# A change to a kernel

A Trainium2 kernel in raw Bass. Each change is traced through the code before it is run; then its result is given, and at the end why.

## The inputs

From the reference program:

~~~python
D_MODEL = 1024
BATCH = 1
SEQ = 2048
DEPTH = 1
GRID_W = 64
CTX_LEN = 256
N_BRANCH = 4
BR_W = D_MODEL // 4
HEAD_DIM = 64
N_HEADS = BR_W // HEAD_DIM
CHUNK = 128
NA_ROWS = 8
NA_COLS = 16
LORA_W = 64
LORA_A = 64
RW_IN = 3 * BR_W + LORA_W + LORA_A
POOL_WINDOWS = (2, 4, 8, 16)
EPS = 1e-6
GN_EPS = 64e-5
IN_COLS = 10 * BR_W + RW_IN + N_BRANCH * D_MODEL
SEGMENTS = (("gm_u", BR_W), ("gm_v", BR_W), ("gm_g", BR_W),
            ("na_q", BR_W), ("na_k", BR_W), ("na_v", BR_W), ("na_g", BR_W),
            ("rw_in", RW_IN), ("rw_g", BR_W),
            ("pl_p", BR_W), ("pl_g", BR_W),
            ("merge", N_BRANCH * D_MODEL))
kernel_name = "hybrid_gmlp_natten_rwkv7_pool_dit"
_drawn_inputs = setup_inputs
def setup_inputs(seed: int = 0) -> dict:
    key = jax.random.key(seed)
    ks = jax.random.split(key, 32)
    f32 = jnp.float32
    def nrm(k, shape, s):
        return jax.random.normal(k, shape, f32) * s
    L, D, H, N = DEPTH, D_MODEL, N_HEADS, HEAD_DIM
    return {
        "x": nrm(ks[0], (BATCH, SEQ, D), 1.0),
        "c": nrm(ks[1], (BATCH, D), 1.0),
        "ctx": nrm(ks[2], (BATCH, CTX_LEN, D), 1.0),
        "c_ctx": nrm(ks[3], (D,), 1.0),
        "ada_w": nrm(ks[4], (L, D, 3 * D), 0.5 * D ** -0.5),
        "ada_b": nrm(ks[5], (L, 3 * D), 0.02),
        "norm_g": 1.0 + nrm(ks[6], (L, D), 0.05),
        "w_in": nrm(ks[7], (L, D, IN_COLS), D ** -0.5),
        "gm_ln_g": 1.0 + nrm(ks[8], (L, H, N), 0.05),
        "gm_ln_b": nrm(ks[9], (L, H, N), 0.02),
        "gm_ws": nrm(ks[10], (L, H, CHUNK, CHUNK), CHUNK ** -0.5),
        "gm_bs": 1.0 + nrm(ks[11], (L, H, CHUNK), 0.05),
        "na_rpb": nrm(ks[12], (L, H, 2 * NA_ROWS - 1, 2 * NA_COLS - 1), 0.1),
        "rw_mu": jax.random.uniform(ks[13], (L, RW_IN), f32, 0.0, 1.0),
        "rw_w0": jax.random.uniform(ks[14], (L, 2, BR_W), f32, -6.0, -1.0),
        "rw_w2": nrm(ks[15], (L, 2, LORA_W, BR_W), 0.1),
        "rw_a0": nrm(ks[16], (L, 2, BR_W), 0.1),
        "rw_a2": nrm(ks[17], (L, 2, LORA_A, BR_W), 0.1),
        "rw_kk": 0.85 + nrm(ks[18], (L, BR_W), 0.05),
        "rw_ka": 1.0 + nrm(ks[19], (L, BR_W), 0.05),
        "rw_rk": nrm(ks[20], (L, H, N), 0.1),
        "rw_gn_g": 1.0 + nrm(ks[21], (L, BR_W), 0.05),
        "rw_gn_b": nrm(ks[22], (L, BR_W), 0.02),
        "pl_w": nrm(ks[23], (L, H, N, N), N ** -0.5),
        "pl_scale": 1.0 + nrm(ks[24], (L, BR_W), 0.1),
        "w_br": nrm(ks[25], (L, N_BRANCH, BR_W, D), BR_W ** -0.5),
        "w_out": nrm(ks[26], (L, D, D), D ** -0.5),
        "final_g": 1.0 + nrm(ks[27], (D,), 0.05),
    }
def setup_inputs(seed=0):
    import zlib
    import numpy as np
    out = dict(_drawn_inputs(seed))
    spreads = {}
    factors = {'ctx': 3.475,
     'c_ctx': 2.74,
     'ada_b': 3.502,
     'norm_g': 3.258,
     'gm_ln_g': 22.473,
     'gm_ln_b': 50.59,
     'gm_bs': 21.47,
     'na_rpb': 200.0,
     'rw_w2': 6.31,
     'rw_a0': 8.0,
     'rw_kk': 199.707,
     'rw_ka': 4.63,
     'rw_gn_g': 51.897,
     'rw_gn_b': 200.0,
     'pl_scale': 16.559}
    for name, (base, spread) in spreads.items():
        noise = np.random.default_rng([zlib.crc32(name.encode()), seed]).standard_normal(out[name].shape)
        drawn = base * np.exp(spread * noise) if base else spread * noise
        out[name] = __import__('jax').numpy.asarray(drawn.astype(out[name].dtype))
    for name, factor in factors.items():
        out[name] = (out[name] * factor).astype(out[name].dtype)
    return out
~~~

## The kernel

This version passes the check below. Parts that the changes do not touch are left out, as marked.

~~~python
import numpy as np
import concourse.bass as bass
from concourse import mybir
from contextlib import ExitStack
F32 = mybir.dt.float32
F32R = mybir.dt.float32r
ALU = mybir.AluOpType
ACT = mybir.ActivationFunctionType
AX = mybir.AxisListType
P = 128
D = 1024
KT = D // P
CTX = 256
SEQ = 2048
NT = CTX + SEQ
BLK = 512
NB = SEQ // BLK
BR = 256
CH = 64
# ... lines 20 to 29 left out
class Signal:
# ... lines 31 to 34 left out
    def mark(self, ins, inc=1):
        ins.then_inc(self.sem, inc)
# ... lines 37 to 41 left out
def front_stage(nc, t, s):
# ... lines 43 to 51 left out
    with ExitStack() as ctx:
# ... lines 53 to 64 left out
        ch, cl = sb("h_ctx_hi", [P, 3, 4, CTX], F32R), sb("h_ctx_lo", [P, 3, 4, CTX], F32R)
# ... lines 66 to 68 left out
        part = xr[:, 0:2, :].rearrange("p a (b t) -> p (a b) t", t=BLK)
        zc = part[:, 3, :].rearrange("p (c t) -> p c t", c=2)
        late, t2 = xr[:, 2, :], xr[:, 2:4, :].rearrange("p a (b t) -> p (a b) t", t=BLK)
        rows = zs[:, 1, :]
        ps = ctx.enter_context(nc.psum_tensor("proj_ps", [P, 8, BLK], F32))
# ... lines 74 to 92 left out
        V, A, T, G = nc.vector, nc.scalar, nc.tensor, nc.gpsimd
# ... lines 94 to 102 left out
        def _(sp):
            def load_raw(q, at):
                k = slice(0, 4) if q in (A11, A21) else slice(4, 8)
# ... lines 106 to 215 left out
        def _(pool):
            G.memset(s["ones"][:], 1.0).then_inc(ones_ready, 1)
            pool.wait_ge(ones_ready, 1)
            G.affine_select(out=s["ident"][:], in_=s["ones"][:], compare_op=ALU.is_equal, fill=0.0,
                            base=0, pattern=[[-1, P]], channel_multiplier=1).then_inc(ident_ready, 1)
        @block.scalar
        def _(act):
# ... lines 223 to 341 left out
            for i in range(2):
                A.copy(ch[:, i, :, :], craw[:, 4 * i:4 * i + 4, :]).then_inc(c_hi, 1)
# ... lines 344 to 346 left out
            A.copy(ch[:, 2, :, :], craw[:, 0:4, :]).then_inc(c_hi, 1)
# ... lines 348 to 370 left out
        def _(dve):
# ... lines 372 to 389 left out
            def sum_w(turn, n):
# ... lines 391 to 394 left out
                elif n == 1:
                    dve.wait_ge(w_sum, turn * 4 + 1)
                    V.tensor_tensor(raw[:, A11, :, :], raw[:, A21, :, :], raw[:, A11, :, :], ALU.subtract).then_inc(w_sum, 1)
                elif n == 2:
# ... lines 399 to 404 left out
            def evict(turn, n):
                q = {2: Z11, 4: Z22, 5: Z21, 6: Z12}.get(n)
                to = part[:, {0: 0, 1: 1, 3: 2}[n], :] if q is None else zs[:, q, :]
# ... lines 408 to 417 left out
                V.tensor_tensor(to, ps[:, BANK[n], :], part[:, {1: 0, 3: 0, 4: 2, 5: 0, 6: 1}[n], :], ALU.add).then_inc(ev, 1)
# ... lines 419 to 439 left out
            def single(half):
# ... lines 441 to 443 left out
                V.tensor_copy(part[:, 0, :], ps[:, 0, :]).then_inc(ev, 1)
# ... lines 445 to 453 left out
                V.tensor_tensor(zs[:, Z12, :], ps[:, 2, :], part[:, 0, :], ALU.add).then_inc(ev, 4)
# ... lines 455 to 600 left out
            def split_ctx(i):
                dve.wait_ge(c_hi, i + 1)
                V.tensor_tensor(cl[:, i, :, :], craw[:, 4 * (i % 2):4 * (i % 2) + 4, :], ch[:, i, :, :].bitcast(F32), ALU.subtract).then_inc(c_lo, 1)
# ... lines 604 to 616 left out
        def _(pe):
# ... lines 618 to 622 left out
            def mm(out, i, hi, lo, o, first):
                for k in range(4):
                    T.matmul(out, wh[:, i, k, :], hi[:, o, k, :], start=(first and k == 0), stop=False, skip_group_check=not first)
                    T.matmul(out, wh[:, i, k, :], lo[:, o, k, :], start=False, stop=False, skip_group_check=not first)
                    last = T.matmul(out, wl[:, i, k, :], hi[:, o, k, :], start=False, stop=(k == 3), skip_group_check=not first)
                return last
            def product(turn, i, fresh=None, c=None):
# ... lines 630 to 640 left out
                last = mm(ps[:, BANK[i], :], i, hh, hl, i, STARTS[i])
                if c is not None and i in (0, 2, 4, 5):
# ... lines 643 to 646 left out
                    last = mm(ps[:, 3 if i < 4 else 4, 0:CTX], i, ch, cl, {0: 0, 2: 1, 4: 0, 5: 2}[i], i in (0, 4))
# ... lines 648 to 656 left out
            def single(half):
# ... lines 658 to 660 left out
                mm(ps[:, 2, :], 0, hh, hl, T1, True)
                mm(ps[:, 0, :], 0, hh, hl, B11, True).then_inc(p_done, 2)
                mm(ps[:, 2, :], 2, hh, hl, B22, False)
                pe.wait_ge(ev, turn * 7 + 1)
                mm(ps[:, 0, :], 2, hh, hl, B21, False).then_inc(p_done, 5)
# ... lines 666 to 704 left out
class Results:
    def __init__(self, ctx, nc, name, results):
        self.sem = ctx.enter_context(nc.semaphore(name))
        self.at = {r: n + 1 for n, r in enumerate(results)}
# ... lines 709 to 711 left out
    def done(self, ins, result):
        assert self.names[self.n % self.each] == result, (self.names[self.n % self.each], result)
        self.n += 1
        ins.then_inc(self.sem, 1)
    def after(self, eng, turn, result):
        eng.wait_ge(self.sem, turn * self.each + self.at[result])
# ... lines 718 to 720 left out
    def own(self, eng, turn, ins, result):
        self.done(ins, result)
        self.after(eng, turn, result)
class Turns:
    def __init__(self, ctx, nc, name, results, each=None, first=0, leaves_out=((), ())):
        self.sem = ctx.enter_context(nc.semaphore(name))
        self.each, self.first = each or len(results), first
        self.at = {r: n + 1 for n, r in enumerate(results)}
        assert len(self.at) == len(results) <= self.each
        self.made = [[r for r in results if r not in leaves_out[d]] for d in range(2)]
        self.adds, self.n = [], [0, 0]
        for d in range(2):
            ends = [self.at[r] - 1 for r in self.made[d][1:]] + [self.each + self.at[self.made[1 - d][0]] - 1]
            self.adds.append({r: e - self.at[r] + 1 for r, e in zip(self.made[d], ends)})
    def done(self, ins, d, *results):
        for result in results:
            want = self.made[d][self.n[d] % len(self.made[d])]
            assert want == result, (want, result)
            self.n[d] += 1
        ins.then_inc(self.sem, sum(self.adds[d][result] for result in results))
    def after(self, eng, unit, result, back=0):
        k = (self.first - back) * self.each + self.at[result]
        if isinstance(unit, tuple):
            n, d = unit
            eng.wait_ge(self.sem, n * (2 * self.each) + (d * self.each + k))
        else:
            eng.wait_ge(self.sem, unit + (k - self.each))
    def own(self, eng, unit, ins, result):
        self.done(ins, unit[1], result)
        self.after(eng, unit, result)
NC_ALL = NT // CH
RB = 256
LEVELS = (1, 2, 4, 8, 16, 32)
DECAY = -float(np.exp(-0.5))
def recurrence_local_stage(nc, t, s, chain):
    with ExitStack() as ctx:
# ... lines 757 to 765 left out
        nx, ny, nt, rx = sb("kk_norm_sq", [P, 8]), sb("kk_norm_inv", [P, 8]), sb("kk_norm_step", [P, 8]), sb("kk_norm_rows", [P, 8, CH])
        AR, Rk = sb("a_r_hat", [P, 2, 2, RB]), sb("r_hat_kept", [P, 2, 2, RB])
        Bh, Kh = sb("b_hat", [P, 2, RB]), sb("k_hat", [P, 2, RB])
        Vt = sb("v_rows", [P, 2, 2 * P])
        Bt, Kt = sb("b_rows", [P, 2, 2 * P]), sb("k_rows", [P, 2, 2 * P])
        MB, MR, MK = sb("m_b", [P, 2, 2, 2, CH]), sb("m_r", [P, 2, 2, 2, CH]), sb("m_k", [P, 2, 2, 2, 2, CH])
        X0 = sb("inv_first", [P, 2, 2, 2, CH])
        X, Z, G = (sb(n, [P, 2, 2, 2, CH]) for n in ("inv", "inv_t", "inv_g"))
        WI, W = sb("w_in_rows", [P, 2, 2, 2, P]), sb("w_rows", [P, 2, 2, 2, P])
# ... lines 775 to 786 left out
        ps = ctx.enter_context(nc.psum_tensor("rw_ps", [P, 8, BLK], F32))
# ... lines 788 to 793 left out
        prep_v = Turns(ctx, nc, "prep_vector", [f"mix{j}" for j in mixes] + ["lw", "L", "Lx", "inc", "ksq"] + newton
                       + ["kd", "kds", "bt", "kk", "R", "kka", "A", "K", "B", "bonus"], U,
                       leaves_out=(("Lx", "inc", "kds", "bt", "bonus"), block_v))
        prep_a = Turns(ctx, nc, "prep_scalar", [f"scaled{j}" for j in mixes]
                       + ["th", "tw0", "tw1", "kkr0", "kkr1", "ta0", "ta1", "u0", "u1", "rrk0", "rrk1", "EI", "EN", "tot"], U,
                       leaves_out=((), block_a))
        main_v = Turns(ctx, nc, "main_vector", ["G1.", "P0.", "Q0.", "P1.", "Q1.", "MK.", "G2.", "G3.", "G4.", "G5.", "Ya0.", "Gs0.", "Ya1.", "Gs1."],
                       U, first=1, leaves_out=(("Ya0.", "Ya1."), ()))
        main_a = Turns(ctx, nc, "main_scalar", ["X1.", "Z1.", "X2.", "Z2.", "Bt.", "X3.", "Z3.", "Kt.", "V.", "X4.", "Z4.", "At.", "MV.", "Z5.",
                                                "W0.", "W1.", "Y0.", "Y1."], U, first=1, leaves_out=((), ("V.", "Y0.", "Y1.")))
# ... lines 804 to 811 stand in the diff
        Pst, Qst, tot = chain["P"], chain["Q"], chain["tot"]
        block = ctx.enter_context(nc.Block())
        row = lambda a: a.rearrange("l (m p) -> p (l m)", p=P)
        NBLK = NT // RB
        first_block = lambda n: isinstance(n, int) and n == 0
        def units(eng, prologue, unit):
# ... lines 818 to 820 left out
            with hinted_loop(nc, eng, 1, NBLK - 1) as n:
                unit(n, 0, (n, 1))
                unit(n, 1, (n + 1, 0))
            unit(NBLK - 1, 0, (NBLK - 1, 1))
            unit(NBLK - 1, 1, None)
        @block.sync
        def _(sp):
            def load(n):
                if not first_block(n):
                    sp.wait_ge(nbr_set, n)
                    prep_a.after(sp, (n - 1, 0), "scaled5")
                c0 = 0 if first_block(n) else n * RB + 1
# ... lines 833 to 858 left out
            with hinted_loop(nc, sp, 1, NBLK - 2) as n:
                turn(n, True)
            turn(NBLK - 2, False)
            turn(NBLK - 1, False)
            sp.wait_ge(g_stored, 16 * 2 * NBLK)
            sp.wait_ge(y_stored, 16 * NBLK)
            sp.wait_ge(b_stored, 16 * NBLK)
            sp.wait_ge(pad_out, 16)
        @block.gpsimd
        def _(pool):
            def neighbours(n):
                pool.wait_ge(z_in, n * 16 + 16)
                if not first_block(n):
                    prep_v.after(pool, (n - 1, 0), "mix5")
                nc.gpsimd.tensor_tensor(nbr[:], zin[:, :, 0:RB], zin[:, :, 2:RB + 2], ALU.add).then_inc(nbr_set, 1)
            def prologue():
                nc.gpsimd.memset(pad[:], 0.0).then_inc(pad_set, 1)
                one = s["ones"]
                for h in range(2):
                    rows = slice(h * CH, (h + 1) * CH)
                    masks.step(pool, nc.gpsimd.affine_select(out=i64[rows, :], in_=one[rows, 0:CH], compare_op=ALU.is_equal, fill=0.0, base=0,
                                                             pattern=[[-1, CH]], channel_multiplier=1))
                for h in range(2):
                    rows = slice(h * CH, (h + 1) * CH)
# ... lines 883 to 890 left out
                for v, b in enumerate(LEVELS):
                    n = CH // (2 * b)
                    view = lambda m: m.rearrange("p (n h b) -> p n h b", h=2, b=b)
                    for d in range(2):
                        for h in range(2):
                            rows = slice(h * CH, (h + 1) * CH)
# ... lines 897 to 908 left out
            def unit(n, d, nxt):
# ... lines 910 to 916 left out
                main_p.after(pool, (n, d), "G1.")
                pool.sem_inc(pool_go, 1)
                main_g.done(nc.gpsimd.tensor_copy(tiled(X0[:]), eight(i64[:, :])), d, "X0.")
                if d == 0 and not (isinstance(n, int) and n == NBLK - 1):
# ... lines 921 to 924 left out
                main_p.after(pool, (n, d), "G5.")
# ... lines 926 to 929 left out
        V, A, T = nc.vector, nc.scalar, nc.tensor
        flat = lambda a: a.rearrange("p a b -> p (a b)")
        eights = lambda a: a.rearrange("p q g m t -> p q (g m) t")
# ... lines 933 to 935 left out
        def _(dve):
# ... lines 937 to 940 left out
            consts_set.mark(V.memset(run1[:].rearrange("p a (c j) -> p a c j", j=CH)[:, :, :, 0:1], 0.0))
            dve.wait_ge(masks.sem, 2)
# ... lines 943 to 948 stand in the diff
            consts_set.mark(V.tensor_scalar(hpar[:], par[:, 3:7, :], 0.5, None, ALU.mult))
            consts_set.mark(V.tensor_scalar(hka[:], par[:, 1, :], 0.5, None, ALU.mult))
# ... lines 951 to 961 left out
            def decay(n, d):
                own = lambda ins, name: prep_v.own(dve, (n, d), ins, name)
# ... lines 964 to 970 left out
            def norms(n):
                own = lambda ins, name: prep_v.own(dve, (n, 0), ins, name)
# ... lines 973 to 976 left out
                for i in range(3):
                    own(V.tensor_tensor(nt[:], ny[:], nx[:], ALU.mult), f"n{i}a")
                    own(V.scalar_tensor_tensor(nt[:], nt[:], -0.5, ny[:], ALU.mult, ALU.mult), f"n{i}b")
                    own(V.scalar_tensor_tensor(ny[:], nt[:], 1.5, ny[:], ALU.add, ALU.mult), f"n{i}c")
# ... lines 981 to 988 left out
            def hats(n, d):
                done = lambda ins, name: prep_v.done(ins, d, name)
# ... lines 991 to 994 left out
                if not (first_block(n) and d == 0):
# ... lines 996 to 1000 left out
                done(V.scalar_tensor_tensor(chunks(AR[:, 0, :, :]), chunks(kk[:]), -1.0, padded(d, d), ALU.mult, ALU.mult), "A")
                prep_v.after(dve, (n, d), "kd")
                done(V.tensor_tensor(Kh[:], kd[:, d], EN[:], ALU.mult), "K")
                prep_v.after(dve, (n, d), "kka")
                done(V.scalar_tensor_tensor(Bh[:], kka[:], 0.5, EN[:], ALU.mult, ALU.mult), "B")
            bits = lambda a: a.bitcast(mybir.dt.int32)
            strict_of = lambda d: flat(tri[:, d, :, :]).rearrange("p (o k) -> p o k", o=1).to_broadcast([P, 8, 2 * CH])
            each_of = lambda mask: mask.rearrange("p (o k t) -> p o k t", o=1, k=1).to_broadcast([P, 2, 4, CH])
            pair_of = lambda bank, at: ps[:, bank:bank + 2, at:at + 256].rearrange("p q (k t) -> p q k t", t=CH)
            def first_scores(n, d):
                if not (first_block(n) and d == 0):
                    main_g.after(dve, (n, d), "MB.", back=1)
                head_p.after(dve, (n, d), "SB.")
                dve.sem_inc(dve_go, 1)
                head_v.done(V.copy_predicated(eights(MB[:]), bits(each_of(tri[:, d, 0, :])), pair_of(2, 0)), d, "MB.")
            def later_scores(n, d):
                head_v.done(V.tensor_tensor(eights(MR[:]), pair_of(2, 256), each_of(tri[:, d, 1, :]), ALU.mult), d, "MR.")
            def first_inverse(n, d):
                if not (first_block(n) and d == 0):
                    main_g.after(dve, (n, d), "X0.", back=1)
                head_p.after(dve, (n, d), "SM.")
                dve.sem_inc(dve_go, 1)
                head_v.done(V.copy_predicated(eights(X0[:]), bits(each_of(lev[:, d, 0, :])), pair_of(6, 0)), d, "X0.")
            def prologue():
# ... lines 1025 to 1028 left out
                rates(0, 0)
                hats(0, 0)
                dve.wait_ge(masks.sem, N_MASKS)
# ... lines 1032 to 1044 stand in the diff
                    to = lambda st: st[:, d, bass.ds(n * 4, 4), :, :].rearrange("p (g c) m j -> p g c m j", c=2)[:, :, c, :, :]
                    tt = tot[:, d, bass.ds(n * 4, 4), :].rearrange("p (g c) (m o) -> p g c m o", c=2, o=1)[:, :, c, :, :]
                    eye = i64[:, :].rearrange("p (a b j) -> p a b j", a=1, b=1).to_broadcast([P, 2, 2, CH])
                    done(V.tensor_tensor(to(Pst), pq[:, :, 0, :, :], eye, ALU.add), f"P{c}.")
                    done(V.tensor_tensor(to(Qst), pq[:, :, 1, :, :], tt.to_broadcast([P, 2, 2, CH]), ALU.mult), f"Q{c}.")
            def unit(n, d, nxt):
                done = lambda ins, *names: main_v.done(ins, d, *names)
                for v in range(1, 6):
                    main_p.after(dve, (n, d), f"G{v}.")
                    mask = lev[:, d, v, :].rearrange("p (a b t) -> p a b t", a=1, b=1).to_broadcast([P, 2, 4, CH])
# ... lines 1055 to 1063 stand in the diff
                        done(V.tensor_tensor(MK[:].rearrange("p q g m a t -> p (q g m) (a t)"),
                                             ps[:, 6:8, :].rearrange("p q (k t) -> p (q k) t", t=2 * CH), strict_of(d), ALU.mult), "MK.")
                    if v == 2 and nxt and d:
# ... lines 1067 to 1079 left out
                if d == 0:
                    prep_p.after(dve, (n, 1), "bonus")
                    if not first_block(n):
# ... lines 1083 to 1087 left out
                main_p.after(dve, (n, d), "GY.")
# ... lines 1089 to 1091 left out
                for c in range(2):
# ... lines 1093 to 1096 left out
                    if c == 0 and not (first_block(n) and d == 0):
                        dve.wait_ge(g_stored, (n * 2 + d) * 16)
                    of_chunk = lambda a: a.rearrange("p m (g c t) -> p c g m t", g=2, c=2)[:, c]
# ... lines 1100 to 1106 stand in the diff
            act.dma_start(par[:, 0, :], row(t["rw_kk"])).then_inc(consts_in, 16)
            act.dma_start(par[:, 1, :], row(t["rw_ka"])).then_inc(consts_in, 16)
# ... lines 1109 to 1112 left out
            def scaled(n):
                act.wait_ge(z_in, n * 16 + 16)
                if not first_block(n):
# ... lines 1116 to 1141 left out
            def exps(n, d):
                own = lambda ins, name: prep_a.done(ins, d, name)
# ... lines 1144 to 1159 left out
            def unit(n, d, nxt):
                own = lambda ins, name: main_a.done(ins, d, name)
                def factor(to, name, bank):
                    main_p.after(act, (n, d), name)
                    own(A.copy(to.rearrange("p q g m t -> p q (g m t)"), ps[:, bank:bank + 2, 0:256]), name)
                def rows(to, name, sent):
                    main_p.after(act, (n, d), sent)
# ... lines 1167 to 1169 left out
                factor(X[:], "X1.", 4)
                if nxt and d:
                    tanh_lo(nxt[0])
                factor(Z[:], "Z1.", 0)
                factor(X[:], "X2.", 4)
                if nxt:
                    rate(*nxt, "tw", lw, 0)
                factor(Z[:], "Z2.", 0)
                rows(Bt, "Bt.", "B.")
                if nxt and d:
                    raw_keys(nxt[0])
                factor(X[:], "X3.", 4)
                if nxt:
                    rate(*nxt, "ta", aa, 2)
                factor(Z[:], "Z3.", 0)
                rows(Kt, "Kt.", "K.")
# ... lines 1186 to 1191 left out
                if d == 0:
                    main_p.after(act, (n, d), "V.")
                    own(A.copy(flat(Vt[:]), ps[:, 6, :]), "V.")
                factor(X[:], "X4.", 4)
                factor(Z[:], "Z4.", 0)
                main_p.after(act, (n, d), "A.")
                own(A.copy(eights(WI[:, :, :, :, 0:CH]), ps[:, 6:8, 0:256].rearrange("p q (k t) -> p q k t", t=CH)), "At.")
# ... lines 1199 to 1202 left out
                main_p.after(act, (n, d), "MV.")
                own(A.copy(eights(WI[:, :, :, :, CH:P]), ps[:, 4:6, 0:256].rearrange("p q (k t) -> p q k t", t=CH)), "MV.")
                factor(Z[:], "Z5.", 0)
                for q in range(2):
                    main_p.after(act, (n, d), "W.")
                    own(A.copy(W[:, q].rearrange("p g m t -> p (g m t)"), ps[:, q, :]), f"W{q}.")
                if d == 0:
                    main_p.after(act, (n, 0), "GY.")
                    for c in range(2):
                        if c == 0 and not first_block(n):
# ... lines 1213 to 1217 left out
        def _(pe):
            mm = lambda o, l, r, start=True, stop=True: T.matmul(o, l, r, start=start, stop=stop)
            half = lambda h: slice(h * CH, (h + 1) * CH)
            tok = lambda g, c: slice(g * P + c * CH, g * P + (c + 1) * CH)
# ... lines 1222 to 1224 left out
            def go():
                pe.sem_inc(pe_go, 1)
            def w_lora(u, back):
                prep_a.after(pe, u, "th", back)
                go()
                for p in range(2):
                    last = mm(ps[:, 6, p * RB:(p + 1) * RB], lora[0:CH, p * P:(p + 1) * P], th[:])
                prep_p.done(last, 0, "tw")
            def a_lora(u, back):
                prep_a.after(pe, u, "tw1", back)
                go()
                for p in range(2):
                    last = mm(ps[:, 6, p * RB:(p + 1) * RB], lora[CH:P, p * P:(p + 1) * P], zf[CH:P, 6, :])
                prep_p.done(last, 0, "ta")
            def key_sums(u, back):
                prep_v.after(pe, u, "ksq", back)
                for g in range(2):
                    for p in range(2):
                        at = g * 4 + p * 2
                        last = mm(ps[:, 4, at:at + 2], ksq[:, p, g * P:(g + 1) * P], J[:, 0:P:CH])
                prep_p.done(last, 0, "ks")
            def norm_columns(u, back, *left_out):
                prep_v.after(pe, u, "rx", back)
                go()
# ... lines 1249 to 1253 left out
            def first_scores(u, back):
                prep_v.after(pe, u, "B", back)
                go()
                for g, m, q, c in tiles:
                    both = ps[half(c), 2 + q, :].rearrange("p (a k t) -> p a k t", a=2, t=CH)[:, :, g * 2 + m, :]
                    last = mm(both, Bh[half(q), m, tok(g, c)], AR[half(q), :, m, tok(g, c)])
                head_p.done(last, 0, "SB.")
            def first_inverse():
                go()
                for g, m, q, c in tiles:
                    at = (g * 2 + m) * CH
                    last = mm(ps[half(c), 6 + q, at:at + CH], AR[half(q), 0, m, tok(g, c)], Bh[half(q), m, tok(g, c)])
                head_p.done(last, 0, "SM.")
            def turned(src, name):
                for g in range(2):
                    for p in range(2):
# ... lines 1270 to 1279 stand in the diff
                            last = mm(ps[half(c), 6 + q, at:at + P], Kh[half(q), m, tok(g, c)], AR[half(q), :, m, tok(g, c)])
                        done(last, "SK.")
                    if v == 2:
                        main_v.after(pe, u, "MK.")
                        if more:
                            main_g.after(pe, u, "lora.", 1)
                            w_lora(u, -1)
                    if v == 3:
                        if more:
                            a_lora(u, -1)
                    if v == 4:
                        if more:
                            key_sums(u, -1)
                            prep_a.after(pe, u, "ta1", -1)
                            prep_v.after(pe, u, "mix5", -1)
                        go()
                        for g in range(2):
                            for p in range(2):
                                at = g * 256 + p * P
                                last = mm(ps[:, 6, at:at + P], zf[:, 4 + p, g * P:(g + 1) * P], chain["centre"][:])
                        done(last, "V.")
                    if v == 5:
                        go()
                        for g, m, q, c in tiles:
                            at, vt = (g * 2 + m) * CH, m * P + q * CH
                            last = mm(ps[half(q ^ c), 4 + q, at:at + CH], MK[half(c), q, g, m, 0, :], Vt[half(c), g, vt:vt + CH])
                        done(last, "MV.")
                        main_a.after(pe, u, "At.")
                        if more:
                            norm_columns(u, -1)
                def between(v):
                    if v == 2:
                        go()
                        turned(Bh, "B.")
                    if v == 3:
                        main_a.after(pe, u, "Bt.")
                        go()
                        turned(Kh, "K.")
                    if v == 4:
                        main_a.after(pe, u, "V.")
                        go()
                        for g in range(2):
                            for m in range(2):
                                at = (g * 2 + m) * CH
                                for q in range(2):
                                    for c in range(2):
                                        last = mm(ps[half(q ^ c), 6 + q, at:at + CH], AR[half(q), 0, m, tok(g, c)], i64[half(q), :])
                        done(last, "A.")
                for v in range(1, 6):
# ... lines 1329 to 1332 left out
                    go()
                    for g, m, q, c in tiles:
                        at = (g * 2 + m) * CH
# ... lines 1336 to 1342 stand in the diff
                    else:
                        main_a.after(pe, u, f"Z{v - 1}.")
                    if v == 4 and more:
                        prep_v.after(pe, u, "nx", -1)
                    main_v.after(pe, u, f"G{v}.")
                    go()
                    if v < 5:
                        for g, m, q, c in tiles:
                            at, j = (g * 2 + m) * CH, at_z(v, q, c)
# ... lines 1352 to 1357 stand in the diff
                        at, j = (g * 2 + m) * CH, at_z(v, q, c)
                        last = mm(ps[z(v + 1, q, c), at_z(v + 1, q, c), at:at + CH], G[z(v, q, c), j, g, m, :], Z[z(v, q, c), j, g, m, :])
                    done(last, f"Z{v}.")
                    between(v)
                if more:
                    prep_v.after(pe, u, "bt", -1)
                    go()
                    prep_p.done(mm(ps[:, 6, :], J[:], flat(kds[:])), 0, "bonus")
                main_a.after(pe, u, "Z5.")
                go()
                for g, m, q, c in tiles:
                    at = (g * 2 + m) * P
                    last = mm(ps[half(c), q, at:at + P], Z[z(6, q, c), q, g, m, :], WI[z(6, q, c), q, g, m, :])
                done(last, "W.")
# ... lines 1372 to 1376 left out
                go()
                for g in range(2):
                    for m in range(2):
                        for part in range(3):
                            for q in range(2):
                                for c in range(2):
                                    at = g * P + m * CH
                                    o_g, o_y = (ps[half(q), 4 + c, i * 256 + at:i * 256 + at + CH] for i in range(2))
                                    if part == 0:
                                        mm(o_g, W[half(c), q, g, m, 0:CH], MR[half(c), q, g, m, :])
                                    elif part == 1:
                                        mm(o_y, W[half(c), q, g, m, CH:P], MR[half(c), q, g, m, :], stop=False)
# ... lines 1389 to 1411 stand in the diff
            w_lora(E, 0)
            a_lora(E, 0)
            key_sums(E, 0)
            norm_columns(E, 0, "bonus")
            first_scores(E, 0)
            first_inverse()
# ... lines 1418 to 1423 stand in the diff
L_BONUS, L_RG, L_BIAS, L_PROBS = L_OUT + BLK, L_OUT + 2 * BLK, L_OUT + 3 * BLK, L_OUT
L_W, L_ROWS = ((0, 2 * D), (0, 4 * D), (0, 6 * D), (1, 4 * D)), 2 * D
# ... lines 1426 to 1432 left out
        chain = {"P": ctx.enter_context(nc.sbuf_tensor("chunk_p", [P, 2, NC_ALL, 2, CH], F32)),
                 "Q": ctx.enter_context(nc.sbuf_tensor("chunk_q", [P, 2, NC_ALL, 2, CH], F32)),
                 "tot": ctx.enter_context(nc.sbuf_tensor("chunk_decay", [P, 2, NC_ALL, 2], F32)),
                 "centre": ctx.enter_context(nc.sbuf_tensor("head_centre", [P, P], F32))}
        recurrence_local_stage(nc, t, s, chain)
        recurrence_chain_stage(nc, t, s, chain)
def recurrence_chain_stage(nc, t, s, chain):
    with ExitStack() as ctx:
        sb = lambda name, shape, dt=F32: ctx.enter_context(nc.sbuf_tensor(name, shape, dt))
        sem = lambda name: ctx.enter_context(nc.semaphore(name))
        CL, CC, NCK = SEQ // CH, CTX // CH, BLK // P
        AHEAD, EACH, STEPS, NK = 2, 8, NC_ALL - 2, 2 * NCK * 2
# ... lines 1445 to 1449 left out
        sq, rows, dev, gout = sb("norm_sq", [P, 2, BLK]), sb("norm_rows", [P, NCK, BR]), sb("norm_dev", [P, 3, 2, BLK]), sb("gm_out", [P, 2, 2, BLK])
        sums, nx, ny, nt = sb("norm_sums", [P, NK]), sb("norm_var", [P, 2, NK]), sb("norm_root", [P, 2, NK]), sb("norm_step", [P, 2, NK])
# ... lines 1452 to 1456 left out
        ps = ctx.enter_context(nc.psum_tensor("chain_ps", [P, 8, BLK], F32))
# ... lines 1458 to 1481 left out
        o_p = Results(ctx, nc, "rw_products", ["o0", "o1"])
# ... lines 1483 to 1485 left out
        V, A, T, G = nc.vector, nc.scalar, nc.tensor, nc.gpsimd
        half = lambda h: slice(h * CH, (h + 1) * CH)
# ... lines 1488 to 1505 left out
        def _(sp):
            cols = lambda b: slice(Z_LAT + b * BLK, Z_LAT + (b + 1) * BLK)
# ... lines 1508 to 1516 left out
            def load_g(b):
                lat = slice(CTX + b * BLK, CTX + (b + 1) * BLK)
                for d in range(2):
                    sp.dma_start(g_of(b)[:, d], t["gT"][d, :, :, lat].rearrange("m p t -> p m t")).then_inc(g_in[b % 2], 16)
            def load_y(b):
                lat = slice(CTX + b * BLK, CTX + (b + 1) * BLK)
# ... lines 1523 to 1528 left out
            def load_gates(b):
                lat = slice(CTX + b * BLK, CTX + (b + 1) * BLK)
# ... lines 1531 to 1537 left out
            def load_na(m, first, name):
                rows = late_part(s["late"], first, NT)
                sp.dma_start(rows[:, :, 0:CTX], z(m, slice(Z_CTX, Z_CTX + CTX))).then_inc(s["na_in"][name], 16)
                sp.dma_start(rows[:, :, CTX:NT], z(m, slice(Z_LAT, Z_LAT + SEQ))).then_inc(s["na_in"][name], 16)
# ... lines 1542 to 1581 left out
            o_p.after(sp, 0, "o1")
            load_gates(2)
            load_y(2)
            sp.dma_start(late_part(s["late"], L_Q, SEQ), z(T_Q, slice(Z_LAT, Z_LAT + SEQ))).then_inc(s["na_in"]["q"], 16)
# ... lines 1586 to 1591 left out
            o_p.after(sp, 3, "o1")
# ... lines 1593 to 1601 left out
        def _(pool):
            def roots(results, b, after, vectors):
                x, y = vectors
                own = lambda ins, name: results.own(pool, b, ins, name)
                after()
                for i in range(3):
                    own(G.tensor_tensor(nt[:, 0], y, x, ALU.mult), f"n{i}a")
                    own(G.tensor_tensor(nt[:, 0], nt[:, 0], y, ALU.mult), f"n{i}b")
                    own(G.tensor_scalar(nt[:, 0], nt[:, 0], -0.5, 1.5, ALU.mult, ALU.add), f"n{i}c")
                    own(G.tensor_tensor(y, y, nt[:, 0], ALU.mult), f"n{i}d")
# ... lines 1612 to 1619 left out
            def mask_bias():
                masks, bias = s["na_masks"], late_part(s["late"], L_BIAS, NDR * GRID)
                pool.wait_ge(s["na_bias_in"], 16 * 4)
                for h in range(2):
                    w = bias[half(h), :, :].rearrange("p m (r c) -> p m r c", c=GRID)
                    for m in range(2):
                        masks.step(pool, G.affine_select(out=w[:, m, :, 0:GRID - 16], in_=w[:, m, :, 0:GRID - 16], compare_op=ALU.is_ge,
                                                         fill=-1e30, base=8, pattern=[[0, NDR], [1, GRID - 16]], channel_multiplier=-1))
                        masks.step(pool, G.affine_select(out=w[:, m, :, 16:GRID], in_=w[:, m, :, 16:GRID], compare_op=ALU.is_gt,
                                                         fill=-1e30, base=8 - 16, pattern=[[0, NDR], [-1, GRID - 16]], channel_multiplier=1))
            for b in range(NB):
# ... lines 1631 to 1637 left out
                gm_g.done(G.tensor_tensor(dev[:, 1], gin[:, b % 2, 0:2, :], gin[:, b % 2, 4:6, :], ALU.mult), "ug")
# ... lines 1639 to 1642 left out
        def _(pe):
# ... lines 1644 to 1661 left out
            def mixed(b, p, part):
                if part == 0:
                    gm_n.after(pe, b, "rows1")
                    gm_v.earlier(pe, b, f"s{p}")
                for c in range(2 * part, 2 * part + 2):
                    for g in (2 * p, 2 * p + 1):
                        last = T.matmul(ps[half(g % 2), 2 + p, c * P:(c + 1) * P], rows[:, c, g * CH:(g + 1) * CH], wt[:, g, :], start=True, stop=True)
                if part:
# ... lines 1670 to 1693 left out
            for b in range(NB):
                for j in range(2 * EACH):
# ... lines 1696 to 1698 left out
                    elif 4 <= j < 8:
# ... lines 1700 to 1703 left out
                    elif j >= 8:
# ... lines 1705 to 1711 left out
            def outputs(b, p):
# ... lines 1713 to 1715 left out
                elif b == 0:
                    gm_n.after(pe, NB - 1, f"rows{p}")
                for c in range(8):
                    for d in range(2):
                        for h in range(2):
                            ch = CC + b * 8 + c
                            i = ch if d == 0 else NC_ALL - 1 - ch + CC
                            last = T.matmul(ps[half(h), 6 * (b % 2) + p, c * CH:(c + 1) * CH], state(d, p, i)[half(h), :],
                                            g_of(b)[half(h), d, p, c * CH:(c + 1) * CH], start=(d == 0), stop=(d == 1))
                o_p.done(last, f"o{p}")
# ... lines 1726 to 1773 left out
        def _(act):
# ... lines 1775 to 1832 left out
            for cols in (slice(0, BLK), slice(BLK, SEQ)):
                A.activation(q[:, :, cols], q[:, :, cols], ACT.Copy, scale=CH ** -0.5).then_inc(s["na_q_scaled"], 1)
        @block.vector
        def _(dve):
# ... lines 1837 to 1886 left out
            for b in range(NB):
                for j in range(2 * EACH):
# ... lines 1889 to 1894 left out
                    if j == 7 + late:
                        if b:
                            gm_n.after(dve, b - 1, "rows1")
                        seed(lambda ins, name: gm_n.own(dve, b, ins, name), sums[:], EPS, b)
# ... lines 1899 to 1904 left out
            def summed(b, p):
                if p == 0:
                    if b == 3:
                        rw_v.after(dve, 0, "out")
                    elif b:
                        gm_v.after(dve, NB - 1, "m1")
                    dve.wait_ge(y_in[b % 2], 16 * (b // 2 + 1))
                o_p.after(dve, b, f"o{p}")
                rw_o.done(V.tensor_tensor(of_block(b)[:, p, :], ps[:, 6 * (b % 2) + p, :], gin[:, b % 2, p, :], ALU.add), f"o{p}")
            def statistics(b):
# ... lines 1915 to 1917 left out
                seed(lambda ins, name: rw_x.own(dve, b, ins, name), ps[:, 5, b * NK:(b + 1) * NK], GN_EPS, b)
            def last_roots():
                x, y, n = nx[:, (NB - 1) % 2], ny[:, (NB - 1) % 2], nt[:, 1]
# ... lines 1921 to 1993 left out
def attention_stage(nc, t, s):
# ... lines 1995 to 1997 left out
    with ExitStack() as ctx:
# ... lines 1999 to 2007 left out
        on = s["heads"]
        st = sb("softmax_stats", [P, 4, 2, 3])
        rsum = sb("softmax_rsum", [P, 2])
        EDGE = 8
# ... lines 2012 to 2015 left out
        ps = ctx.enter_context(nc.psum_tensor("na_ps", [P, 8, BLK], F32))
# ... lines 2017 to 2022 left out
        row = lambda name, r: Results(ctx, nc, name, r)
# ... lines 2024 to 2026 left out
        bs = row("back_scalar", ["P0", "P1"])
# ... lines 2028 to 2030 left out
        V, A, T = nc.vector, nc.scalar, nc.tensor
        half = lambda h: slice(h * CH, (h + 1) * CH)
# ... lines 2033 to 2050 left out
        def _(sp):
            lat = slice(Z_LAT, Z_LAT + SEQ)
# ... lines 2053 to 2066 left out
            for first, end in PARTS:
# ... lines 2068 to 2085 left out
                c = slice(first * GRID, end * GRID)
# ... lines 2087 to 2089 left out
            for b in range(NB):
                sp.wait_ge(pl_out, b + 1)
                c = slice(b * BLK, (b + 1) * BLK)
                sp.dma_start(t["branchT"][6:8, :, c].rearrange("m p t -> p m t"), pg[:, :, c]).then_inc(pl_stored, 16)
        @block.gpsimd
        def _(pool):
# ... lines 2096 to 2116 left out
            step = lambda ins: pstep.step(pool, ins)
            G = nc.gpsimd
            W = SEQ + 2 * EDGE
            mid = slice(EDGE, EDGE + SEQ)
            for p in range(2):
                pool.wait_ge(pool_in, 16 * (p + 1))
                step(G.tensor_tensor(s2[:, 1:W], pp[:, 0:W - 1], pp[:, 1:W], ALU.add))
                step(G.tensor_tensor(s4[:, 2:W - 1], s2[:, 1:W - 2], s2[:, 3:W], ALU.add))
                if p:
                    step(G.tensor_tensor(s8[:, 4:W - 3], s4[:, 2:W - 5], s4[:, 6:W - 1], ALU.add))
                    step(G.tensor_tensor(s2[half(1), 8:W - 7], s8[half(1), 4:W - 11], s8[half(1), 12:W - 3], ALU.add))
                for h, src in enumerate((s8, s2) if p else (s2, s4)):
                    c, w = half(h), 2 << (2 * p + h)
                    for sd, cols in ((0, slice(EDGE, 2 * EDGE)), (1, slice(SEQ, SEQ + EDGE))):
# ... lines 2131 to 2140 left out
            for k in range(KT):
                rows = s["wo_rows"][:, k * D:(k + 1) * D]
                G.tensor_tensor(rows, rows, q[:, 0, 0:D], ALU.mult).then_inc(scaled, 1)
# ... lines 2144 to 2319 left out
def merge_and_output_stage(nc, t, s):
    NP, NTT = 4, SEQ // P
    with ExitStack() as ctx:
# ... lines 2323 to 2337 left out
        ps = ctx.enter_context(nc.psum_tensor("late_ps", [P, 4, 2, BLK], F32))
# ... lines 2339 to 2344 left out
        tiles, first_bank = sem("out_products"), sem("first_bank_products")
# ... lines 2346 to 2351 left out
        V, A, T = nc.vector, nc.scalar, nc.tensor
# ... lines 2353 to 2611 left out
def late_stages(nc, t, s):
    EDGE = 8
# ... lines 2614 to 2632 left out
    half, first = L_W[i]
# ... lines 2634 to 2649 left out
        ctx.enter_context(nc.allow_non_contiguous_dma(reason="parameters as columns"))
# ... lines 2651 to 2678 left out
~~~

## The check

Each version is built for the chip and then run in the instruction-level simulator with its race detector on. The run must end, and the outputs must be finite and agree with the reference within bounds. A version can fail by a data race, a semaphore race, a deadlock, NaN or inf, wrong values, a read of memory that it has not written, or a refusal by the build. The simulator fills memory that was never written with NaN and refuses most reads of bytes that still belong to an earlier tile.

## Change 1, to the kernel above

~~~diff
--- before.py
+++ after.py
@@ -804,8 +804,8 @@
         main_g = Turns(ctx, nc, "main_pool", ["Z.", "R.", "X0.", "lora.", "MB."], U, first=1)
         head_v = Turns(ctx, nc, "head_vector", ["MB.", "X0.", "MR."], U)
         prep_p = Turns(ctx, nc, "prep_products", ["tw", "ta", "ks", "rnT", "bonus"])
-        main_p = Turns(ctx, nc, "main_products", ["G1.", "SK.", "X1.", "Z1.", "G2.", "X2.", "Z2.", "B.", "G3.", "X3.", "Z3.", "K.",
-                                                  "G4.", "V.", "X4.", "Z4.", "A.", "G5.", "MV.", "Z5.", "W.", "GY.", "PQ."])
+        main_p = Turns(ctx, nc, "main_products", ["G1.", "PQ.", "X1.", "SK.", "Z1.", "G2.", "X2.", "Z2.", "B.", "G3.", "X3.", "Z3.", "K.",
+                                                  "G4.", "V.", "X4.", "Z4.", "A.", "G5.", "MV.", "Z5.", "W.", "GY."])
         head_p = Turns(ctx, nc, "head_products", ["SB.", "SM."])
         nbr_set, pe_go, dve_go, kept_set, centre_set = (sem(n) for n in ("neighbours_set", "pe_go", "dve_go", "kept_identities_set", "centre_set"))
         pool_go, lora_set = sem("pool_go"), sem("first_lora_set")
@@ -943,6 +943,8 @@
             eye = i64[:, :].rearrange("p (o t) -> p o t", o=1).to_broadcast([P, 8, CH])
             for kept in (MB, X0):
                 V.tensor_copy(kept[:].rearrange("p q g m t -> p (q g m) t"), eye).then_inc(kept_set, 1)
+            for rows in (W, Bt, Kt, Vt):
+                V.memset(rows[:], 0.0).then_inc(kept_set, 1)
             dve.wait_ge(consts_in, 16 * 12)
             consts_set.mark(V.tensor_scalar(omu[:], mu[:], -1.0, 1.0, ALU.mult, ALU.add))
             consts_set.mark(V.tensor_scalar(hmu[:], mu[:], 0.5, None, ALU.mult))
@@ -1032,13 +1034,14 @@
                 for d in range(2):
                     ident = i64[:, :].rearrange("p (o t) -> p o t", o=1).to_broadcast([P, len(LEVELS) - 1, CH])
                     consts_set.step(dve, V.tensor_tensor(lev[:, d, 1:, :], lev[:, d, 1:, :], ident, ALU.add))
-                dve.wait_ge(kept_set, 2)
+                dve.wait_ge(kept_set, 6)
                 first_scores(0, 0)
                 first_inverse(0, 0)
                 later_scores(0, 0)
                 dve.sem_inc(main_v.sem, main_v.each)
-            def last_products(n, d, done):
-                main_p.after(dve, (n, d), "PQ.")
+            def last_products(n, d, done, after=None):
+                if after:
+                    main_p.after(dve, after, "PQ.")
                 prep_a.after(dve, (n, d), "tot")
                 for c in range(2):
                     pq = ps[:, c, :].rearrange("p (g q m j) -> p g q m j", g=2, q=2, m=2)
@@ -1055,9 +1058,9 @@
                     done(V.tensor_tensor(eights(G[:]), ps[:, 2:4, 0:256].rearrange("p q (k t) -> p q k t", t=CH), mask, ALU.mult), f"G{v}.", *(("P0.", "Q0.", "P1.", "Q1.") if v == 1 and d == 0 and first_block(n) else ()))
                     if v == 1:
                         if d:
-                            last_products(n, 0, done)
+                            last_products(n, 0, done, (n, 1))
                         elif not first_block(n):
-                            last_products(n - 1, 1, done)
+                            last_products(n - 1, 1, done, (n, 0))
                         if nxt and d:
                             mix(nxt[0], (6,))
                         main_p.after(dve, (n, d), "SK.")
@@ -1100,7 +1103,7 @@
                     done(V.tensor_tensor(of_chunk(gst[:]), ps[:, 4 + c, 0:256].rearrange("p (g m t) -> p g m t", g=2, m=2),
                                          of_chunk(Rk[:, d]), ALU.add), f"Gs{c}.")
             units(dve, prologue, unit)
-            last_products(NBLK - 1, 1, lambda ins, name: ins.then_inc(dve_go, 1))
+            last_products(NBLK - 1, 1, lambda ins, name: ins.then_inc(dve_go, 1), (NBLK, 0))
         @block.scalar
         def _(act):
             act.dma_start(mu[:], row(t["rw_mu"])).then_inc(consts_in, 16)
@@ -1270,10 +1273,28 @@
                         at = g * 256 + p * P
                         last = T.transpose(ps[:, 7, at:at + P], src[:, p, g * P:(g + 1) * P], s["ident"][:])
                 main_p.done(last, 0, name)
+            def chunk_products():
+                go()
+                for g in range(2):
+                    for m in range(2):
+                        at = g * 256 + m * CH
+                        for part in range(3):
+                            for q in range(2):
+                                for c in range(2):
+                                    ch = slice(m * P + q * CH, m * P + (q + 1) * CH)
+                                    bh = Bt[half(c), g, ch]
+                                    o_p, o_q = (ps[half(q), c, at + i * P:at + i * P + CH] for i in range(2))
+                                    if part == 0:
+                                        mm(o_p, W[half(c), q, g, m, 0:CH], bh)
+                                    elif part == 1:
+                                        mm(o_q, bh, W[half(c), q, g, m, CH:P], stop=False)
+                                    else:
+                                        last = mm(o_q, Kt[half(c), g, ch], Vt[half(c), g, ch], start=False)
+                return last
             def unit(u, more):
                 done = lambda ins, name: main_p.done(ins, 0, name)
                 def beside(v):
-                    if v == 1:
+                    if v == 0:
                         go()
                         for g, m, q, c in tiles:
                             at = (g * 2 + m) * P
@@ -1336,7 +1357,10 @@
                         x = X0[half(c), q, g, m, :] if v == 1 else X[half(c), q, g, m, :]
                         last = mm(ps[z(v, q, c), 2 + at_z(v, q, c), at:at + CH], MB[half(c), q, g, m, :], x)
                     done(last, f"G{v}.")
-                    beside(v)
+                    if v == 1:
+                        done(chunk_products(), "PQ.")
+                    else:
+                        beside(v)
                     if v == 1:
                         main_g.after(pe, u, "Z.")
                         main_a.after(pe, u, "Y1.", 1)
@@ -1352,6 +1376,7 @@
                             last = mm(ps[half(c), 4 + q, at:at + CH], Z[z(v, q, c), j, g, m, :], G[z(v, q, c), j, g, m, :])
                         done(last, f"X{v}.")
                         if v == 1:
+                            beside(0)
                             main_v.after(pe, u, "Q1.")
                             go()
                     for g, m, q, c in tiles:
@@ -1389,23 +1414,6 @@
                                     else:
                                         last = mm(o_y, Vt[half(c), g, m * P + q * CH:m * P + (q + 1) * CH], MK[half(c), q, g, m, 1, :], start=False)
                 done(last, "GY.")
-                go()
-                for g in range(2):
-                    for m in range(2):
-                        at = g * 256 + m * CH
-                        for part in range(3):
-                            for q in range(2):
-                                for c in range(2):
-                                    ch = slice(m * P + q * CH, m * P + (q + 1) * CH)
-                                    bh = Bt[half(c), g, ch]
-                                    o_p, o_q = (ps[half(q), c, at + i * P:at + i * P + CH] for i in range(2))
-                                    if part == 0:
-                                        mm(o_p, W[half(c), q, g, m, 0:CH], bh)
-                                    elif part == 1:
-                                        mm(o_q, bh, W[half(c), q, g, m, CH:P], stop=False)
-                                    else:
-                                        last = mm(o_q, Kt[half(c), g, ch], Vt[half(c), g, ch], start=False)
-                done(last, "PQ.")
             E = U
             pe.wait_ge(centre_set, 1)
             pe.wait_ge(lora_set, 1)
@@ -1418,6 +1426,7 @@
             with nc.Fori(E, 2 * NBLK * E, E, engines=bass.OrderedEngineSet([pe.engine]), hint_back_edge=True, head_slot={pe.engine: 0}) as u:
                 unit(u, True)
             unit(2 * NBLK * E, False)
+            main_p.done(chunk_products(), 0, "G1.", "PQ.")
 LATE = 4 * NC_ALL * CH
 L_G, L_K, L_Q, L_V = 0, 0, NT, NT + SEQ
 L_OUT = L_V + NT
~~~

### Trace

1. Hunks in order.
 - `main_p` list: "PQ." moves from last to second and "SK." moves behind "X1.". Only that semaphore's values change.
 - DVE start: four `V.memset` over W, Bt, Kt, Vt, each adding 1 to `kept_set`.
 - DVE prologue: the `kept_set` wait goes from 2 to 6. `last_products` takes the unit whose "PQ." it awaits.
 - DVE unit: passes (n, 1) or (n, 0).
 - DVE tail: passes (NBLK, 0).
 - PE: `chunk_products` is defined (banks 0, 1; reads W, Bt, Kt, Vt). The SK branch becomes `v == 0`.
 - PE v == 1: calls `chunk_products` after G1, then `beside(0)` after X1.
 - PE unit end: the old PQ block is removed.
 - PE tail: one extra `chunk_products` with "G1." and "PQ.".

2. Does the name list match the order of the `done` calls? The new list is G1, PQ, X1, SK, Z1, G2, X2, Z2, B, G3, X3, Z3, K, G4, V, X4, Z4, A, G5, MV, Z5, W, GY: 23 names, as before. In the code, `done(last, "G1.")` is followed by `done(chunk_products(), "PQ.")`, then X1, then `beside(0)` with its `done(last, "SK.")`, then Z1. The assertion in `Turns.done` holds. From v = 2 the order is the old one, with GY last. `leaves_out` is empty, so every add is 1, including GY, whose add is 23 + 1 - 1 - 23 + 1 = 1.

3. Does the tail call fit? The loop runs u = E to (2·NBLK - 1)·E, then one more unit, giving 2·NBLK units of 23. Each emitted unit advances `n[0]` by 23, so the next expected names are G1 then PQ, and `main_p.done(chunk_products(), 0, "G1.", "PQ.")` satisfies both and adds 2. NBLK = 2304/256 = 9, so the final value is 18·23 + 2 = 416. The DVE tail wait for (NBLK, 0) "PQ." is 9·46 + 2 = 416, and is met exactly once the last matmul completes.

4. Do the shifted waits pick up the right products?
 - DVE unit (n, 1) calls `last_products(n, 0, done, (n, 1))`. It waits n·46 + 23 + 2, which is PQ issued inside PE unit (n, 1), before that unit rewrites anything. That product reads the rows of (n, 0).
 - DVE unit (n, 0), n > 0, stores block n-1, d = 1, after n·46 + 2.
 - The first unit stores nothing. Its G1 evacuation carries "P0." to "Q1." as extra increments, so the PE wait for "Q1." is met there.
 - The last unit (8, 1) is stored by the tail call.
 Every pair (n, d) is stored once, and the index `bass.ds(n * 4, 4)` still uses the stored unit, not the awaited one.

5. Are the operands still those of the previous unit when PQ runs late?
 - Bt: ACT rewrites it in `rows(Bt, "Bt.", "B.")` after this unit's "B.", position 9, past PQ at position 2.
 - Kt: rewritten after "K.", position 13.
 - Vt: `main_p.after(act, (n, d), "V.")`, position 15, only for d == 0. Unit (n, 1) uses the same Vt, and PQ for it runs in (n+1, 0) ahead of "V.".
 - W: rewritten after "W.", position 21.
 Matmuls complete in program order, per the Trainium skill's TensorE page, so an increment at "B." implies PQ has finished reading. The write-after-read side closes in all four.

6. Are they written when PQ reads them? The previous unit's GY matmuls already read W, Vt and MK, so W and Vt were awaited there; the waits in lines 1372 to 1376 are not printed. Kt and Bt are copied by ACT before W0 and W1 in program order and on the same semaphore, so a wait for W1 covers them.

7. What does the very first PQ read? Unit (0, 0) has no predecessor, so the bytes are those of the memsets. W[:] is [128, 2, 2, 2, 128], with all elements covered, and Bt, Kt, Vt are [128, 2, 256]. They are plain fp32 SBUF memsets on VectorE, legal. Is PE ordered behind them? DVE executes `dve.wait_ge(kept_set, 6)`, with 2 copies plus 4 memsets all complete, and only then makes "MB." and "X0." in `first_scores` and `first_inverse`. G1 multiplies `MB` by `X0`, so it must follow those results; the exact wait lies in lines 1329 to 1332, left out. PQ follows G1 on PE. The zeros yield a finite result that nobody stores. ACT's first write to Bt comes after a `main_p` value later than PQ, hence after the memset. The `kept_set` increments all come from DVE, and no other wait on it is printed.

8. Banks 0 and 1. PQ writes `at + i * P` with at = g·256 + m·64, filling columns 0 to 511 in both halves. Who still reads there? ACT's W0 and W1 copies were awaited before GY, since GY reads W. GY itself writes `4 + c`, and the Y, Ya and Gs readers use banks 4 and 5. Formerly PQ results sat in banks 0 and 1 from the unit's end until Q1, so the new tenancy, G1 to Q1, lies within the old one. DVE reads `ps[:, c, :]` after "PQ."; the next PE write there is Z1, behind `main_v.after(pe, u, "Q1.")`. G1 and DVE's G1 evacuation use banks 2 and 3, so DVE reading those while PE writes 0 and 1 is not a bank collision.

9. In the first unit "Q1." arrives with the G1 evacuation and nobody reads PQ. Z1 overwrites it from the same engine, in order. In the tail, PQ overwrites banks last held by W, already copied out.

10. Accumulation bits: the moved block keeps part 0, 1, 2 inside each (g, m). The `start` of part 1 in a given bank and half comes before the `start=False` of part 2 that adds to it, and no other start falls between for that bank and half: q picks the half, c picks the bank. Nothing on PE is interleaved with the group.

11. SK later, banks 6 and 7. Its branch keeps its own body. It now follows X1, which writes banks 4 and 5. Bank 6/7 readers from before (X0, At, bonus) are only further in the past. The next writer, `w_lora` in bank 6, follows `main_v.after(pe, u, "MK.")`, and MK is the evacuation of SK. Kh and AR are read slightly later; the hats' waits in 991 to 1000 are not printed, yet `turned(Kh, "K.")` and the A products read Kh and the first half of AR later still in the same unit, and DVE itself waits for "SK." in that unit before it makes the next hats, so an overwrite must already wait past SK.

12. Could this deadlock? DVE: G1 evacuation, wait PQ, P and Q, mix, wait SK. PE: G1 and PQ with no new wait, then "Z." and the previous "Y1.", "G1.", X1, SK, then "Q1.". PQ depends on nothing DVE has yet to do. SK comes before the "Q1." wait and needs no Q. ACT's "X1." wait follows the renumbered value 3. `tot` for the stored unit was produced a unit earlier. No cycle.

13. Weighing: counts, first and last trips, buffers and banks all close. The riskiest new access is the first trip's read of W, Bt, Kt and Vt, closed by `dve.wait_ge(kept_set, 6)` ahead of `first_scores(0, 0)`. What remains is the unprinted waits, such as another use of "PQ." or `kept_set`. The forecast is a pass.

Verdict before the run: it passes the check (chance of passing: 88 in 100).

### Result

The version failed with a data race.

~~~text
PsumBankConflict: PSUM bank conflict (core 0): PE WRITE(rw_ps) and the earlier PE WRITE(rw_ps) both use PSUM bank 0, partitions 64-95, and nothing orders them: the earlier instruction is PE instruction #5543 and engine PE is only synchronized with PE instructions through #5496. PSUM collision: two Tensor Engine matmuls from different row tiles (stationary operands at SBUF partitions 0 and 64, tiling mode 64x64) write the same PSUM bank quadrant (partitions 64-127 and 64-127) without ordering. The PE array runs different row tiles of one tiling mode concurrently; on trn2 this is NRT error 1004 (PSUM_COLLISION) at 4 or more fp32 columns per matmul and silently wrong sums at 1-2 columns.
Prior Instruction I-6388 :  PE Matmult out=[dt.float32@rw_ps_set+262592:[[4096, 64], [1, 64]]] in=[dt.float32@v_rows_set+448:[[512, 64], [1, 64]], dt.float32@k_rows_set+448:[[512, 64], [1, 64]]] start_tensor_calc=False stop_tensor_calc=True tile_size=(64, 64) tile_position=(0, 64) 
Current Instruction I-6436 :  PE Matmult out=[dt.float32@rw_ps_set+262144:[[4096, 64], [1, 64]]] in=[dt.float32@inv_t_set+32768:[[512, 64], [1, 64]], dt.float32@inv_g_set+32768:[[512, 64], [1, 64]]] start_tensor_calc=True stop_tensor_calc=True tile_size=(64, 64) tile_position=(64, 64) 
~~~

## Trying a fix

The earlier write is `chunk_products` part 2 for `c` = 0, `q` = 1: `Kt` and `Vt` from SBUF partition 0 into bank 0, partitions 64-127, columns 448-511. The current write is Z1, from `Z` and `G` at partition 64, into the same quadrants. Different row tiles of one tiling mode run concurrently, so queue order does not suffice here. Later units are ordered: `last_products` awaits "PQ." before making "Q1.", which PE awaits. In unit (0, 0) the G1 evacuation carries "P0." to "Q1." after awaiting only "G1.", now issued before PQ. Moving PQ there set this off. The repair tried here puts those increments behind "PQ.". DVE is the right place: its tuple unit addresses `main_p` in steps of 23, whereas PE's `u` advances by `U`, which the other lists likely make larger.

~~~diff
--- before.py
+++ after.py
@@ -1055,4 +1055,6 @@
                 for v in range(1, 6):
                     main_p.after(dve, (n, d), f"G{v}.")
+                    if v == 1 and d == 0 and first_block(n):
+                        main_p.after(dve, (n, d), "PQ.")
                     mask = lev[:, d, v, :].rearrange("p (a b t) -> p a b t", a=1, b=1).to_broadcast([P, 2, 4, CH])
                     done(V.tensor_tensor(eights(G[:]), ps[:, 2:4, 0:256].rearrange("p q (k t) -> p q k t", t=CH), mask, ALU.mult), f"G{v}.", *(("P0.", "Q0.", "P1.", "Q1.") if v == 1 and d == 0 and first_block(n) else ()))
~~~

In unit (0, 0) DVE now waits for `main_p` at 2 before the G1 evacuation, so PE's waits for "G1." and "Q1." both imply that PQ has completed, and Z1 follows it. PE issues PQ without needing that evacuation, so no cycle arises, and no increment count changes. A second fault could still show in the later SK or in an unprinted wait, but the printed banks and counts close, so a pass is likely. Chance of passing: 85 in 100.

The patched version passed the check.

The run confirms that the order in unit (0, 0) was the fault; the patched version was not run on a chip. The patch cures it with more order than Z1 needs: the G1 evacuation, and so X1, also wait for PQ once. The overlap given up is theirs with PQ, on the first trip. PE could instead wait before Z1 for 2 on the semaphore of `main_p`, since later units are already ordered through "Q1."; this was not run. The try's "likely" size of `U` rests on left-out lines.

## Why change 1 failed

The Trainium skill's PSUM page says that different row tiles may not write one bank and quadrant at the same time, and that software must keep them apart. Before the change no PQ preceded the first unit's Z1, and every later Z1 stood behind `last_products`. If the two overlapped in time on a chip, it would be NRT error 1004, since these products are 64 columns wide; whether they overlap is not run.

The trace in hindsight. Step 9 went wrong: "Z1 overwrites it from the same engine, in order." It took PE program order as enough. The printed operands show one side: `Kt[half(c), g, ch]` with c = 0 is row tile 0. Z1's operands and output go through `z` and `at_z`, whose definitions are left out, so the trace should have left open whether its row tile differs. Step 9 even noted that "Q1." arrives with the G1 evacuation, which is why the order is missing, and closed the point.

Step 8 rests on the Q1 wait for the first unit too, and step 4 took the extra increments as harmless. Step 13 is then false where it says that the first trip and the banks close, and where it names the read of the zeroed rows as the riskiest new access. Step 5's statement that a "B." increment implies PQ has finished reading stands, but it miscounts one position: "W." is the 22nd name, not the 21st, which changes nothing in its argument. Step 12's "No cycle" agrees with the patched version's run. Step 2's list of 23 names and step 3's 416 recount correctly.

To carry over. When PE products move in front of another PE write of the same PSUM bank and quadrant, check for row tiles that differ, and check on the first trip that the wait between them really follows the moved products, not increments handed out early.
